# A change to a kernel

A Trainium2 kernel in raw Bass. Each change is traced through the code before it is run; then its result is given, and at the end why.

## The inputs

From the reference program:

~~~python
D_MODEL = 1024
BATCH = 1
SEQ = 256
DEPTH = 1
DEC_BATCH = 8
DEC_SEQ = 8
PAST_LEN = 2048
PAGE_SIZE = 128
D_MIX = D_MODEL
H_A = 4
DK_A = D_MIX // 2 // H_A
DV_A = D_MIX // 2 // H_A
H_B = 4
DV_B = D_MIX // 2 // H_B
DK_B = DV_B // 2
CONV_W = 4
CONV_CH = H_A * (2 * DK_A + DV_A)
CHUNK = 64
N_EXPERTS = 32
TOP_K = 4
D_FF = D_MODEL
SWIGLU_LIMIT = 7.0
SWIGLU_ALPHA = 1.702
MOE_BLOCK = 128
PLE_DIM = 256
EPS = 1e-6
NEG = -1e30
SPLITS = (CONV_CH, H_A * DV_A, H_A, H_A,
          H_B * DK_B, H_B * DK_B, H_B * DV_B, H_B * DV_B, H_B, H_B)
IN_W = sum(SPLITS)
kernel_name = "hymba_gdn_mlstm_moe_ple_step"
~~~

The reference program's inputs, by name, type and shape:

~~~text
x_prompt: float32 [1, 256, 1024]
x_sample: float32 [8, 8, 1024]
p_prompt: float32 [1, 1, 256, 256]
p_sample: float32 [1, 8, 8, 256]
state_conv: float32 [1, 8, 3, 1536]
state_gdn: float32 [1, 8, 4, 128, 128]
state_mlstm_c: float32 [1, 8, 4, 64, 128]
state_mlstm_n: float32 [1, 8, 4, 64]
state_mlstm_m: float32 [1, 8, 4]
norm_attn_g: float32 [1, 1024]
w_in: float32 [1, 1024, 3600]
conv_w: float32 [1, 4, 1536]
gdn_a_log: float32 [1, 4]
gdn_dt_bias: float32 [1, 4]
gdn_norm_g: float32 [1, 128]
mlstm_i_bias: float32 [1, 4]
mlstm_f_bias: float32 [1, 4]
mlstm_norm_g: float32 [1, 512]
w_out: float32 [1, 1024, 1024]
norm_moe_g: float32 [1, 1024]
router_w: float32 [1, 1024, 32]
router_b: float32 [1, 32]
expert_w_gu: float32 [1, 32, 1024, 2048]
expert_b_gu: float32 [1, 32, 2048]
expert_w_down: float32 [1, 32, 1024, 1024]
expert_b_down: float32 [1, 32, 1024]
norm_ple_g: float32 [1, 1024]
ple_gate_w: float32 [1, 1024, 1024]
ple_w: float32 [1, 256, 1024]
final_norm_g: float32 [1024]
~~~

## The kernel

This version passes the check below. Parts that the changes do not touch are left out, as marked.

~~~python
from contextlib import ExitStack
import concourse.bass as bass
from concourse import mybir
F32 = mybir.dt.float32
I32 = mybir.dt.int32
F32R = mybir.dt.float32r
ALU = mybir.AluOpType
ACT = mybir.ActivationFunctionType
AX = mybir.AxisListType.X
P = 128
D = 1024
KD = D // P
FF = 1024
H = 4
DK = 128
DQ = 64
CW = 4
NCH = 12
NSEQ = 8
LS = 8
TP = 256
NTOK = TP + NSEQ * LS
ROWS = [128, 128, 64]
OFF = [0, 128, 256]
NE = 32
TOPK = 4
PLE = 256
EPS = 1e-6
NEG = -1e30
LIMIT = 7.0
ALPHA = 1.702
SL = 64
NOV = 24
NB = NE + NOV
SLOTW = 2048
NGU = 8
NDN = 4
NCK = NGU + NDN
NSLOT = 12
XCW = CW - 1 + TP
XCS = CW - 1 + LS
XC = XCW + NSEQ * XCS
C_Z, C_AB, C_QB, C_VB, C_OB, C_IF = 1536, 2048, 2056, 2568, 3080, 3592
def bc(ap, axis, n):
    v = ap.unsqueeze(axis)
    shape = list(v.shape)
    shape[axis] = n
    return v.to_broadcast(shape)
def build(nc, a, o):
    with ExitStack() as ctx:
        sems = {}
        def sb(name, shape, dt=F32):
            return ctx.enter_context(nc.sbuf_tensor(name, shape, dt))
        def sem(name):
            if name not in sems:
                sems[name] = ctx.enter_context(nc.semaphore(name))
            return sems[name]
        ring = sb("ring", [P, NSLOT * SLOTW])
        X = sb("X", [P, 3, D])
        XS = sb("XS", [P, 3, D])
# ... lines 61 to 65 left out
        SC = sb("SC", [P, 15, H * P])
# ... lines 67 to 70 left out
        before = sb("before", [P, P])
# ... lines 72 to 105 left out
        nst = sb("nst", [P, 4, 3])
# ... lines 107 to 112 left out
        posb = sb("posb", [P, 3, NB])
# ... lines 114 to 118 left out
        MPREV, MCUM, MT, MNEW, DEN, RDEN, EINT, EMT, WL, FT = range(10)
        PB = [ctx.enter_context(nc.psum_tensor(f"bank{i}", [P, 512], F32)) for i in range(8)]
        at = 0
        def take(n):
            nonlocal at
            at += n
            return ring[:, at - n:at]
# ... lines 126 to 130 left out
        S = take(NSEQ * H * DK).rearrange("p (s h v) -> p s h v", s=NSEQ, h=H)
# ... lines 132 to 143 left out
        def buf(i):
            return SC[:, i, :].rearrange("p (h x) -> p h x", h=H)
        xbuf = [xs[:, 512 * i:512 * i + 512].rearrange("p (h x) -> p h x", h=H) for i in range(4)]
        B_DG, B_ED, B_P1, B_O = buf(0), buf(1), buf(2), buf(13)
        B_A = [buf(3), xbuf[0], buf(3)]
        B_T = [buf(4), xbuf[1], buf(4)]
        B_W = [buf(5), xbuf[2], buf(5)]
        B_Y = [buf(6), xbuf[3], buf(6)]
        B_QK = [buf(7), buf(9), buf(7)]
        B_VB = [buf(8), buf(11), buf(8)]
        B_KBG = [None, buf(12), buf(9)]
        B_KD = [buf(10), buf(14), buf(10)]
        B_WT = [None, xbuf[0], qkv[:, 4:8, 256:320]]
        B_VN = [buf(0), buf(0), buf(12)]
        B_ON = [buf(2), buf(2), buf(0)]
        stage = SC[:, 14, :]
        M_DG, M_P, M_S, M_ST, M_KW = buf(2), buf(3), buf(4), buf(5), buf(6)
        M_NUM = scf[:, 7 * 512:7 * 512 + H * 129].rearrange("p (h v) -> p h v", h=H)
        M_N = [buf(10), buf(10), buf(11)]
        DIAG = {"gdn0": 1, "gdn1": 2, "m0": 3, "m1": 4, "gdn2": 5, "m2": 6}
        NLV = [7, 7, 3]
        e_at = 0
        def etake(n):
            nonlocal e_at
            e_at += n
            assert e_at <= 15 * 512
            return scf[:, e_at - n:e_at]
        SEL = etake(3 * SL).rearrange("p (t s) -> p t s", t=3)
        SELG = etake(3 * P).rearrange("p (t h s) -> p t h s", t=3, h=2)
        SELT = etake(3 * P)
# ... lines 174 to 180 left out
        yS = etake(512)
        gT = etake(NTOK)
        mgain = qm[:, :, :].rearrange("p c t -> p (c t)")[:, 0:D]
# ... lines 184 to 200 left out
        def tok_dram(pair, t):
            return pair[0][OFF[t]:OFF[t] + P, :] if t < 2 else pair[1]
# ... lines 203 to 206 left out
        def slot(c):
            return ring[:, c * SLOTW:(c + 1) * SLOTW]
        def pair_cols(m):
            return slice(2 * P * (m // 2) + m % 2, 2 * P * (m // 2 + 1), 2)
        def load_chunk(eng, e, c):
            if c < NGU:
                src, dst = w_gu[e, :, c, :], slot(c)
            else:
                src, dst = w_dn[e, :, c - NGU, :], slot(c)
            eng.dma_start(dst, src).then_inc(sem(f"w_full{c}"), 16)
        def used(b, c):
            if type(b) is int and b == 0:
                return c + 1
            return NCK * b - NDN + c + 1
        GROUPS = [("k", 512), ("q", 0), ("v", 1024), ("qkb", C_QB), ("vb", C_VB), ("z", C_Z), ("ob", C_OB)]
        NG = len(GROUPS)
        PROD = [(g, c) for g in range(NG) for c in range(3 if GROUPS[g][0] == "vb" else 4)]
        CONSTS = {"consts0": 1, "consts1": 2, "consts2": 3}
        ROUTED = {"larg": 1, "member": 2, "gates": 3, "tables": 4}
        TURNED = {"pT_ps": 1, "pos_ps": 2, "gT_ps": 3}
        TAKEN = {"pT": 1, "lexp": 2, "gT": 3}
        block = ctx.enter_context(nc.Block())
        @block.sync
        def _(sp):
# ... lines 231 to 290 left out
            sp.wait_ge(sem("qC_ps"), 2)
            sp.dma_start(mgain, a["norm_moe_g"].to_broadcast([P, D])).then_inc(sem("mgain_in"), 16)
            sp.wait_ge(sem("Cs_done"), 2)
            sp.dma_start(o["c_s"].rearrange("o s (q h) k v -> (h k) (o s q) v", h=2),
# ... lines 295 to 341 left out
            sp.wait_ge(sem("out"), 16 * (1 + NSEQ + 3))
        @block.gpsimd
        def _(pool):
            n = [0]
            def link(ins):
                n[0] += 1
                ins.then_inc(sem("pool_chain"), 1)
                pool.wait_ge(sem("pool_chain"), n[0])
            def keep(ap, pattern, base, cm, fill, op=ALU.is_ge):
                link(nc.gpsimd.affine_select(out=ap, in_=ap, compare_op=op, fill=fill, base=base, pattern=pattern,
                                             channel_multiplier=cm))
            def fill(ap, v):
                link(nc.gpsimd.memset(ap, v))
            fill(ident[:], 0.0)
            keep(ident[:], [[-1, P]], 0, 1, 1.0, ALU.not_equal)
            nc.gpsimd.memset(ones[:], 1.0).then_inc(sem("consts"), 1)
            fill(epsc[:, 0:1], EPS)
            fill(epsc[:, 1:2], float(DK) * EPS)
            fill(mhalf[:], -0.5)
            fill(xc[:, :, 0:CW - 1], 0.0)
            fill(va[:, :, :, DK:DK + 1], 1.0)
            fill(qm[:], 0.0)
            fill(g16[:], 0.0)
            fill(gcb[:], 0.0)
            fill(gto[:], 0.0)
            fill(nst[:], 1.0)
            fill(lg[:], 0.0)
            fill(XS[64:128, 2, :], 0.0)
            nc.gpsimd.memset(ms[:], 0.0).then_inc(sem("consts"), 1)
            def rsqrt(ready, count, done, out, in_):
                pool.wait_ge(sem(ready), count)
                sh = list(in_.shape)
                e = mhalf[0:sh[0], :] if len(sh) == 2 else None
                nc.gpsimd.tensor_tensor(out, in_, e.to_broadcast(sh), ALU.pow).then_inc(sem(done), 1)
            def gain_rows(t):
                R = ROWS[t]
                pool.wait_ge(sem("xs"), 3 + t + 1)
                nc.gpsimd.tensor_tensor(XS[0:R, t, :], XS[0:R, t, :], mgain[0:R, :], ALU.mult).then_inc(sem("XN"), 1)
            rsqrt("ms", 1, "rs", nst[:, 2, :], nst[:, 1, :])
            def segments(ap, cols=False):
                v = ap if cols else ap.rearrange("p (s i) -> p s i", s=NSEQ)
                z = [] if cols else [[0, LS]]
                keep(v, [[-LS, NSEQ]] + z, 0, 1, 0.0)
                keep(v, [[LS, NSEQ]] + z, LS - 1, -1, 0.0)
            fill(upto[:], 1.0)
            keep(upto[:], [[1, P]], 0, -1, 0.0)
            fill(seg_s[:], 1.0)
            segments(seg_s[:])
            fill(inds[:], 1.0)
            segments(inds[:], True)
            link(nc.gpsimd.tensor_tensor(upto_s[:], upto[0:64, 0:64], seg_s[:], ALU.mult))
            fill(before[:], 1.0)
            keep(before[:], [[1, P]], -1, -1, 0.0)
            fill(negU[:], 0.0)
            keep(negU[:], [[1, P]], 0, -1, NEG)
            link(nc.gpsimd.tensor_scalar(negU_s[:], upto_s[:], -1.0, -NEG, ALU.add, ALU.mult))
            fill(negL[:], 0.0)
            keep(negL[:], [[-1, P]], 0, 1, NEG)
            link(nc.gpsimd.tensor_scalar(negL_s[:], seg_s[:], -1.0, -NEG, ALU.add, ALU.mult))
            keep(negL_s[:], [[-1, 64]], 0, 1, NEG)
            fill(lastr[:], 1.0)
# ... lines 403 to 408 left out
            for l in range(7):
# ... lines 410 to 414 left out
                keep(v, [[2 * s, nb], [0, s]], s - 1, -1, 0.0)
            link(nc.gpsimd.iota(iota_i[:], [[1, SL]], base=0, channel_multiplier=0))
            nc.gpsimd.tensor_copy(iota_s[:], iota_i[:]).then_inc(sem("consts"), 1)
            order = [4, 5, 6, 7, 0, 1, 2, 3]
            for i, c in enumerate(order):
                pool.wait_ge(sem("silu"), i + 1)
                if i >= 2:
                    pool.wait_ge(sem("nrm"), i - 1)
                nc.gpsimd.tensor_tensor(SC[:, 4 + i % 2, 0:NTOK], qkv[:, c, :], qkv[:, c, :], ALU.mult).then_inc(sem("sq"), 1)
            for c in range(8):
                pool.wait_ge(sem("szo"), c + 1)
                gain = pcol[:, 72:73] if c < 4 else pcol[:, 69 + c:70 + c]
                nc.gpsimd.tensor_scalar(szo[:, c, :], szo[:, c, :], gain, None, ALU.mult).then_inc(sem("szg"), 1)
            for t in range(3):
                for i in range(2):
                    R = ROWS[t]
                    rsqrt("hms", 2 * t + i + 1, "hrs", ms[0:R, t, 10 + i, :], st[0:R, t, i, :])
            pool.wait_ge(sem("mgain_in"), 16)
            for t in range(3):
                R = ROWS[t]
                rsqrt("ms", 2 + t, "rs", nst[0:R, 2, t:t + 1], nst[0:R, 1, t:t + 1])
                if t > 0:
                    gain_rows(t - 1)
            gain_rows(2)
            for i in range(6):
                t = [0, 1, 2, 0, 1, 2][i]
                rsqrt("ms", 5 + i, "rs", nst[0:ROWS[t], 2, t:t + 1], nst[0:ROWS[t], 1, t:t + 1])
        @block.tensor
        def _(pe):
            mm = nc.tensor.matmul
            turn = nc.tensor.transpose
            def bank(b, R, h, w):
                return PB[b][0:R, h * P:h * P + w]
# ... lines 448 to 456 left out
            def turn_x():
                for t in range(3):
                    R = ROWS[t]
                    pe.wait_ge(sem("xs"), t + 1)
                    for hb in range(2):
                        i = 2 * t + hb
                        if i >= 2:
                            pe.wait_ge(sem("xT"), i - 1)
                        for k in range(4):
                            c = 4 * hb + k
                            last = turn(PB[4 + i % 2][:, k * P:k * P + R], XS[0:R, t, c * P:c * P + P], ident[0:R, 0:R])
                        last.then_inc(sem("xsT"), 1)
            def turn_rows_x(t, banks):
                R = ROWS[t]
                for hb in range(2):
                    for k in range(4):
                        c = 4 * hb + k
                        last = turn(PB[banks[hb]][:, k * P:k * P + R], X[0:R, t, c * P:c * P + P], ident[0:R, 0:R])
                    last.then_inc(sem("xsT"), 1)
# ... lines 476 to 479 left out
            for t in range(3):
                R = ROWS[t]
# ... lines 482 to 502 left out
            def fill(n):
                for _ in range(n):
                    if filled[0] < KD * len(PROD):
                        project(filled[0] // KD, filled[0] % KD)
                        filled[0] += 1
            def norm_pair(p):
                if p == 0:
                    pe.wait_ge(sem("rows_out"), 2)
                for i in (2 * p, 2 * p + 1):
                    pe.wait_ge(sem("sq"), i + 1)
                    if i >= 2:
                        pe.wait_ge(sem("nrm_out"), i - 1)
                    mm(PB[1 + i % 2][:, 0:NTOK], ones[:], SC[:, 4 + i % 2, 0:NTOK], start=True, stop=True).then_inc(sem("nrm"), 1)
# ... lines 516 to 518 left out
            for t in range(3):
                R = ROWS[t]
# ... lines 521 to 554 left out
            def turn_decay(t):
                R = ROWS[t]
                pe.wait_ge(sem("P1"), t + 1)
                for h in range(H):
                    last = turn(bank(5, R, h, R), B_P1[0:R, h, 0:R], ident[0:R, 0:R])
                last.then_inc(sem("A_ps"), 1)
            def invert_y(t, l, b):
                R = ROWS[t]
                for h in range(H):
                    last = mm(bank(b, R, h, R), B_A[t][0:R, h, 0:R], ident[0:R, 0:R] if l == 0 else B_W[t][0:R, h, 0:R],
                              start=True, stop=True)
                last.then_inc(sem("Y_ps"), 1)
            def invert_tw(t, l, b):
                R = ROWS[t]
                Tl = [ident[0:R, 0:R] if l == 0 else B_T[t][0:R, h, 0:R] for h in range(H)]
                if l < NLV[t] - 1:
                    for h in range(H):
                        mm(bank(b, R, h, R), B_Y[t][0:R, h, 0:R], Tl[h], start=True, stop=True)
                for h in range(H):
                    last = mm(bank(b + 1, R, h, R), Tl[h], B_Y[t][0:R, h, 0:R], start=True, stop=True)
                last.then_inc(sem("TW_ps"), 1)
# ... lines 576 to 582 left out
            pe.wait_ge(sem("A"), 1)
# ... lines 584 to 586 left out
            pe.wait_ge(sem("A"), 2)
# ... lines 588 to 600 left out
            def w_out_part(t, i0, i1):
                if i0 == 0:
                    pe.wait_ge(sem("wo_in"), 16)
                    pe.wait_ge(sem("x1"), 2 * t)
                for i in range(i0, i1):
                    n, k = divmod(i, KD)
                    ins = mm(PB[4 - 4 * n][:, :], xT[:, k, OFF[t]:OFF[t] + P], wo[:, k, 512 * n:512 * n + 512],
                             start=(k == 0), stop=(k == KD - 1))
                    if k == KD - 1:
                        ins.then_inc(sem("x1_ps"), 1)
            def router(t):
                R = ROWS[t]
                pe.wait_ge(sem("xT"), 6 + 2 * t + 2)
                for k in range(KD):
                    last = mm(PB[6][0:R, NE * t:NE * t + NE], xT[:, k, OFF[t]:OFF[t] + R], rw[:, k, :],
                              start=(k == 0), stop=(k == KD - 1))
                last.then_inc(sem("lg_ps"), 1)
# ... lines 618 to 625 left out
                    pe.wait_ge(sem("A"), 3)
# ... lines 627 to 683 left out
                pe.wait_ge(sem("on"), t + 1)
# ... lines 685 to 756 left out
            for k in range(KD):
                for n in range(2):
                    last = mm(PB[5][64 * n:64 * n + 64, :], xT[:, k, 256:320], wo[:, k, 512 * n:512 * n + 512],
                              start=(k == 0), stop=(k == KD - 1), skip_group_check=True)
            last.then_inc(sem("x1_ps"), 1)
            pe.wait_ge(sem("rw_in"), 32)
# ... lines 763 to 768 left out
            for t in range(3):
                R = ROWS[t]
# ... lines 771 to 774 left out
            def ple_part(t):
                for n in range(2):
                    for k in range(2):
                        last = mm(PB[3 + 4 * n][0:ROWS[t], :], pT[:, k, OFF[t]:OFF[t] + ROWS[t]], plw[:, k, 512 * n:512 * n + 512],
                                  start=(k == 0), stop=(k == 1))
                    last.then_inc(sem("pw_ps"), 1)
            ple_part(0)
            pe.wait_ge(sem("routed"), ROUTED["member"])
            for t in range(3):
                R = ROWS[t]
                for u in range(t + 1):
                    last = mm(PB[1][0:R, NE * t:NE * t + NE], (before if u == t else ones)[0:ROWS[u], 0:R], t3[0][0:ROWS[u], u, :],
                              start=(u == 0), stop=(u == t))
            for u in range(3):
                last = mm(PB[1][:, 96:96 + NE], ones[0:ROWS[u], :], t3[0][0:ROWS[u], u, :], start=(u == 0), stop=(u == 2))
            last.then_inc(sem("turned"), 1)
            for t in (1, 2):
                pe.wait_ge(sem("pw"), 2 * t)
                ple_part(t)
            pe.wait_ge(sem("pw"), 6)
            def gather(b):
                pe.wait_ge(sem("sel"), b + 1)
                for t in range(3):
                    for h in range(2):
                        last = mm(PB[7][SL * h:SL * h + SL, :], SEL[:, t, :], XS[:, t, 512 * h:512 * h + 512],
                                  start=(t == 0), stop=(t == 2), skip_group_check=True)
                last.then_inc(sem("xrow_ps"), 1)
            def turn_rows(b):
                pe.wait_ge(sem("xrow"), b + 1)
                for j in range(4):
                    last = turn(PB[7][:, P * j:P * j + P], xrow[:, P * j:P * j + P], ident[:, :])
                last.then_inc(sem("xg_ps"), 1)
            def turn_select(b):
                pe.wait_ge(sem("selg"), b + 1)
                pe.wait_ge(sem("up"), b + 1)
                for t in range(3):
                    last = turn(PB[2][:, P * t:P * t + P], SELG[:, t, :, :].rearrange("p h s -> p (h s)"), ident[:, :])
                last.then_inc(sem("selT_ps"), 1)
            def scatter(b, t):
                if t == 0:
                    pe.wait_ge(sem("selT"), b + 1)
                    pe.wait_ge(sem("yS"), b + 1)
                pe.wait_ge(sem("x2"), 6 * b + 2 * t + 1)
                for h in range(2):
                    last = mm(PB[5 + h][:, :], SELT[SL * h:SL * h + SL, P * t:P * t + P], yS[SL * h:SL * h + SL, :],
                              start=True, stop=True)
                last.then_inc(sem("x2_ps"), 1)
            def up_chunk(b, c):
                pe.wait_ge(sem(f"w_full{c}"), 16 * b + 16)
                w = slot(c)
                for j in range(2):
                    for h in range(2):
                        last = mm(PB[j][SL * h:SL * h + SL, :], xg[:, c % 4, c // 4, :], w[:, FF * h + 512 * j:FF * h + 512 * j + 512],
                                  start=(c == 0), stop=(c == NGU - 1), skip_group_check=True)
                last.then_inc(sem("w_used"), 1)
            def down_chunk(b, c, at):
                pe.wait_ge(sem(f"w_full{at}"), 16 * b + (16 if at == c else 32))
                w = slot(at)
                for kk in range(2):
                    for h in range(2):
                        last = mm(PB[4][SL * h:SL * h + SL, :], act_t[:, 2 * (c - NGU) + kk, :], w[:, D * kk + 512 * h:D * kk + 512 * h + 512],
                                  start=(c == NGU and kk == 0), stop=(c == NCK - 1 and kk == 1), skip_group_check=True)
                last.then_inc(sem("w_used"), 1)
            def turn_hidden(b):
                pe.wait_ge(sem("hS"), b + 1)
                if not (type(b) is int and b == 0):
                    pe.wait_ge(sem("selT"), b)
                for m in range(KD):
                    last = turn(PB[2 + m // 4][:, P * (m % 4):P * (m % 4) + P], hS[:, pair_cols(m)], ident[:, :])
                last.then_inc(sem("hT_ps"), 1)
            def down(b):
                pe.wait_ge(sem("act"), b + 1)
                for c in range(NGU, NCK):
                    down_chunk(b, c, c)
            def expert(b, age):
                pe.wait_ge(sem("xg"), b + 1)
                for c in range(NGU):
                    up_chunk(b, c)
                    if age == 0 and c == 2:
                        for t in range(3):
                            last = turn(PB[2][0:NE, OFF[t]:OFF[t] + ROWS[t]], gateb[0:ROWS[t], t, 0:NE], ident[0:ROWS[t], 0:ROWS[t]])
                        last.then_inc(sem("turned"), 1)
                    if age >= 2 and 1 <= c <= 3:
                        scatter(b - 2, c - 1)
                    if c == 4:
                        gather(b + 1)
                    if c == 6:
                        turn_rows(b + 1)
                if age >= 1:
                    turn_select(b - 1)
                    down(b - 1)
                turn_hidden(b)
            pe.wait_ge(sem("XN"), 3)
            gather(0)
            turn_rows(0)
            expert(0, 0)
            expert(1, 1)
            rest = pe.value_load(ntot[0:1, 0:1], min_val=NE - 2, max_val=NB - 3)
            with pe.Fori(0, rest) as i:
                expert(i + 2, 2)
            last_b = rest + 1
            SUMB = [(5, 6), (7, 3), (0, 1)]
            def sum_slots(t, start, stop):
                for h in range(2):
                    last = mm(PB[SUMB[t][h]][0:ROWS[t], :], SELT[SL * h:SL * h + SL, OFF[t]:OFF[t] + ROWS[t]],
                              yS[SL * h:SL * h + SL, :], start=start, stop=stop, skip_group_check=True)
                return last
            def sum_bias(t):
                for n in range(2):
                    mm(PB[SUMB[t][n]][0:ROWS[t], :], gT[0:NE, OFF[t]:OFF[t] + ROWS[t]], bdr[:, 512 * n:512 * n + 512],
                       start=False, stop=False, skip_group_check=True)
            pe.wait_ge(sem("selT"), rest + 1)
            pe.wait_ge(sem("yS"), rest + 1)
            pe.wait_ge(sem("x2"), 6 * rest + 1)
            pe.wait_ge(sem("taken"), TAKEN["gT"])
            pe.wait_ge(sem("bdr_in"), 16)
            for t in (0, 2):
                sum_slots(t, True, False)
                sum_bias(t)
            pe.wait_ge(sem("xg"), last_b + 2)
            pe.wait_ge(sem("up"), last_b + 1)
            sum_slots(1, True, False)
            sum_bias(1)
            turn_select(last_b)
# ... lines 899 to 901 left out
            pe.wait_ge(sem("selT"), last_b + 1)
            pe.wait_ge(sem("yS"), last_b + 1)
            for t in range(3):
                sum_slots(t, False, True).then_inc(sem("x2_ps"), 1)
            def ple_gate(t):
                R = ROWS[t]
                pe.wait_ge(sem("xT"), 12 + 2 * t + 2)
                for n in range(2):
                    for k in range(KD):
                        last = mm(PB[SUMB[t][n]][0:R, :], xT[:, k, OFF[t]:OFF[t] + R], wple[:, k, 512 * n:512 * n + 512],
                                  start=(k == 0), stop=(k == KD - 1))
                    last.then_inc(sem("gate_ps"), 1)
# ... lines 914 to 925 left out
            for k in range(KD):
                for n in range(2):
                    last = mm(PB[0][64 * n:64 * n + 64, :], xT[:, k, 256:320], wple[:, k, 512 * n:512 * n + 512],
                              start=(k == 0), stop=(k == KD - 1), skip_group_check=True)
            last.then_inc(sem("gate_ps"), 2)
        @block.scalar
        def _(act):
            A = nc.scalar.activation
            n = [0]
            def link(ins):
                n[0] += 1
                ins.then_inc(sem("act_chain"), 1)
                act.wait_ge(sem("act_chain"), n[0])
            def squares(t, scratch):
                R = ROWS[t]
                return A(scratch[0:R, :], X[0:R, t, :], ACT.Square, accum_out=nst[0:R, 0, t:t + 1])
            act.wait_ge(sem("consts"), CONSTS["consts1"])
            act.wait_ge(sem("x_in"), 48)
            for t in range(3):
                last = squares(t, XS[:, t, :])
                last.then_inc(sem("ss"), 1)
            act.wait_ge(sem("pcolT"), 1)
            A(pcol[:, :], PB[0][:, 0:77], ACT.Copy).then_inc(sem("pcol"), 1)
            act.wait_ge(sem("rows_used"), 1)
            for w in range(CW - 1):
                last = A(xc[:, :, XCW + w::XCS], PB[1][:, 0:24 * NCH].rearrange("p (c s w) -> p c s w", c=NCH, w=CW - 1)[:, :, :, w],
                         ACT.Copy)
            last.then_inc(sem("rows_out"), 1)
            A(bgu[:].rearrange("p c e -> p (c e)"), PB[2][:, :], ACT.Copy).then_inc(sem("rows_out"), 1)
            act.wait_ge(sem("small_in"), 96)
            act.wait_ge(sem("zabs"), 1)
            link(A(z8[:].rearrange("p t g -> p (t g)"), t8[:].rearrange("p t g -> p (t g)"), ACT.Exp, scale=-1.0))
            A(beta[:], g16[:, :, 4:8], ACT.Exp, scale=-1.0).then_inc(sem("expg"), 1)
            A(coef[:, 0:4], bc16[:, 0:4], ACT.Exp).then_inc(sem("expg"), 1)
            A(z8[:].rearrange("p t g -> p (t g)"), z8[:].rearrange("p t g -> p (t g)"), ACT.Ln, bias=ones[:, 0:1])\
                .then_inc(sem("expg"), 1)
            def seqs(ap, c):
                return ap
            def proj_out(j):
# ... lines 965 to 968 left out
                if name in ("k", "q", "v"):
                    ch = {"q": 0, "k": 4, "v": 8}[name] + c
                    A(xc[:, ch, CW - 1:XCW], src[:, 0:TP], ACT.Copy)
                    last = A(xc[:, ch, XCW:XC].rearrange("p (s x) -> p s x", s=NSEQ)[:, :, CW - 1:XCS],
                             src[:, TP:NTOK].rearrange("p (s x) -> p s x", s=NSEQ), ACT.Copy)
                elif name == "qkb" and c < 2:
                    A(qm[0:64, 2 * c, :], src[0:64, 0:NTOK], ACT.Copy, scale=DQ ** -0.5)
                    last = A(qm[64:128, 2 * c + 1, :], src[64:128, 0:NTOK], ACT.Copy, scale=DQ ** -0.5)
                elif name == "qkb":
                    last = A(kp[:, c - 2, :], src[:, 0:NTOK], ACT.Copy)
                elif name == "vb":
                    R = ROWS[c]
                    last = A(va[0:R, c, :, 0:DK], src[0:R, :].rearrange("p (h v) -> p h v", h=H), ACT.Copy)
                elif name == "z":
                    act.wait_ge(sem("proj"), j + 1)
# ... lines 984 to 992 left out
            def silu(i):
                ch = (4 + i) if i < 4 else (i - 4 if i < 8 else i)
                act.wait_ge(sem("conv"), i + 1)
                src = scf[:, 512 * (i % 2):512 * (i % 2) + XC]
                A(qkv[:, ch, 0:TP], src[:, 0:TP], ACT.Silu)
                A(qkv[:, ch, TP:NTOK].rearrange("p (s x) -> p s x", s=NSEQ),
                  src[:, XCW:XC].rearrange("p (s x) -> p s x", s=NSEQ)[:, :, 0:LS], ACT.Silu).then_inc(sem("silu"), 1)
            def roots(p):
                for i in (2 * p, 2 * p + 1):
                    act.wait_ge(sem("nrm"), i + 1)
                    if i >= 2:
                        act.wait_ge(sem("qkn"), i - 1)
                    q = i >= 4
                    A(SC[:, 2 + i % 2, 0:NTOK], PB[1 + i % 2][:, 0:NTOK], ACT.Sqrt, bias=epsc[:, 1:2] if q else epsc[:, 0:1],
                      scale=float(DK) if q else 1.0).then_inc(sem("nrm_out"), 1)
            def decay(t):
                R = ROWS[t]
                act.wait_ge(sem("edarg"), t + 1)
                A(B_ED[0:R, :, 0:R], B_ED[0:R, :, 0:R], ACT.Exp).then_inc(sem("ed"), 1)
            for j in range(len(PROD)):
# ... lines 1013 to 1026 left out
                if j == 13:
                    act.wait_ge(sem("silu"), NCH)
                    act.wait_ge(sem("conv"), NCH)
                    for c in range(3):
                        act.wait_ge(sem("cnewT"), 4 * c + 4)
                        A(crow[0:27, 512 * c:512 * c + 512], PB[3 + c][0:27, :], ACT.Copy).then_inc(sem("crow"), 4)
            for t in range(3):
                R = ROWS[t]
                if t == 2:
                    decay(2)
                act.wait_ge(sem("marg"), t + 1)
                A(ms[0:R, t, EINT:EMT + 1, :], ms[0:R, t, EINT:EMT + 1, :], ACT.Exp).then_inc(sem("mexp"), 1)
                A(M_P[0:R, :, 0:R], M_P[0:R, :, 0:R], ACT.Exp).then_inc(sem("pexp"), 1)
                act.wait_ge(sem("warg"), t + 1)
                A(ms[0:R, t, WL:FT + 1, :], ms[0:R, t, WL:FT + 1, :], ACT.Exp).then_inc(sem("wexp"), 1)
            def scale_rows(t):
                R = ROWS[t]
                act.wait_ge(sem("rs"), 1 + t + 1)
                A(XS[0:R, t, :], X[0:R, t, :], ACT.Copy, scale=nst[0:R, 2, t:t + 1]).then_inc(sem("xs"), 1)
            act.wait_ge(sem("dC_ps"), 4)
            for t in range(2):
                act.wait_ge(sem("x1"), 2 * t + 2)
                squares(t, XS[:, t, :]).then_inc(sem("ss"), 1)
            for t in range(2):
                scale_rows(t)
            act.wait_ge(sem("x1"), 6)
            squares(2, XS[:, 2, :]).then_inc(sem("ss"), 1)
            scale_rows(2)
            act.wait_ge(sem("turned"), TURNED["pT_ps"])
            for k in range(2):
                last = A(pT[:, k, :], PB[3 + 2 * k][:, 0:NTOK], ACT.Copy)
            last.then_inc(sem("taken"), 1)
            def ple_out(t):
                for n in range(2):
                    act.wait_ge(sem("pw_ps"), 2 * t + n + 1)
                    A(pw[t][0:ROWS[t], 512 * n:512 * n + 512], PB[3 + 4 * n][0:ROWS[t], :], ACT.Copy).then_inc(sem("pw"), 1)
            ple_out(0)
            act.wait_ge(sem("routed"), ROUTED["larg"])
# ... lines 1065 to 1067 left out
            def take_rows(b):
                act.wait_ge(sem("xrow_ps"), b + 1)
                A(xrow, PB[7][:, :], ACT.Copy).then_inc(sem("xrow"), 1)
            def take_gathered(b):
                act.wait_ge(sem("xg_ps"), b + 1)
                A(xg.rearrange("p j h s -> p (j h s)"), PB[7][:, :], ACT.Copy).then_inc(sem("xg"), 1)
            def take_hidden(b):
                act.wait_ge(sem("w_used"), used(b, NGU - 1))
                A(hS[:, 0:512], PB[0][:, :], ACT.Copy)
                A(hS[:, 512:1024], PB[1][:, :], ACT.Copy).then_inc(sem("hS"), 1)
            def take_select(b):
                act.wait_ge(sem("selT_ps"), b + 1)
                A(SELT, PB[2][:, 0:3 * P], ACT.Copy).then_inc(sem("selT"), 1)
            def take_y(b):
                act.wait_ge(sem("w_used"), used(b + 1, NCK - 1))
                A(yS, PB[4][:, :], ACT.Copy).then_inc(sem("yS"), 1)
            def gate(b):
                act.wait_ge(sem("gt"), b + 1)
                A(sg, gt, ACT.Sigmoid, scale=ALPHA).then_inc(sem("sig"), 1)
            def expert(b, age):
                if age >= 1:
                    gate(b - 1)
                if age == 0:
                    act.wait_ge(sem("turned"), TURNED["gT_ps"])
                    A(gT[0:NE, :], PB[2][0:NE, 0:NTOK], ACT.Copy).then_inc(sem("taken"), 1)
                take_rows(b + 1)
                take_hidden(b)
                take_gathered(b + 1)
                if age >= 1:
                    take_select(b - 1)
                    take_y(b - 1)
# ... lines 1099 to 1108 left out
            act.wait_ge(sem("w_used"), NCK * last_b + NCK)
            A(yS, PB[4][:, :], ACT.Copy).then_inc(sem("yS"), 1)
            SUMB = [(5, 6), (7, 3), (0, 0)]
            for t in range(3):
                act.wait_ge(sem("x1"), 6 + 2 * t + 2)
                squares(t, XS[:, t, :]).then_inc(sem("ss"), 1)
            for i in range(6):
                t, m = i // 2, i % 2
                R = ROWS[t]
# ... lines 1118 to 1121 left out
                r0 = 64 if i == 5 else 0
                A(gsc[i % 2][0:R, :], PB[SUMB[t][m]][r0:r0 + R, :], ACT.Sigmoid, scale=nst[0:R, 2, t:t + 1]).then_inc(sem("gate"), 1)
                if m == 1:
                    act.wait_ge(sem("x3"), i + 1)
                    squares(t, XS[:, t, :]).then_inc(sem("ss"), 1)
        @block.vector
        def _(dve):
            V = nc.vector
            n = [0]
            def link(ins):
                n[0] += 1
                ins.then_inc(sem("dve_chain"), 1)
                dve.wait_ge(sem("dve_chain"), n[0])
            def tell(ins, name, by=1):
                ins.then_inc(sem(name), by)
            def norm():
                dve.wait_ge(sem("ss"), 3)
                tell(V.tensor_scalar(nst[:, 1, :], nst[:, 0, :], 1.0 / D, EPS, ALU.mult, ALU.add), "ms")
                dve.wait_ge(sem("rs"), 1)
                for t in range(3):
                    R = ROWS[t]
                    tell(V.tensor_scalar(XS[0:R, t, :], X[0:R, t, :], nst[0:R, 2, t:t + 1], None, ALU.mult), "xs")
            def mean_square(i, t):
                R = ROWS[t]
                dve.wait_ge(sem("ss"), i)
                tell(V.tensor_scalar(nst[0:R, 1, t:t + 1], nst[0:R, 0, t:t + 1], 1.0 / D, EPS, ALU.mult, ALU.add), "ms")
            def xT_out(nth, t, gain, banks):
                R = ROWS[t]
                for hb in range(2):
                    dve.wait_ge(sem("xsT"), 6 * nth + 2 * t + hb + 1)
                    src = PB[banks[hb]][:, :].rearrange("p (k x) -> p k x", k=4)[:, :, 0:R]
                    tell(V.tensor_tensor(xT[:, 4 * hb:4 * hb + 4, OFF[t]:OFF[t] + R], src,
                                         bc(pcol[:, gain + 4 * hb:gain + 4 * hb + 4], 2, R), ALU.mult), "xT")
            def add_attention(t):
                for n in range(2):
                    dve.wait_ge(sem("x1_ps"), 2 * t + n + 1)
                    dst = X[:, t, 512 * n:512 * n + 512]
                    tell(V.tensor_tensor(dst, dst, PB[4 - 4 * n][:, :], ALU.add), "x1")
            norm()
            dve.wait_ge(sem("pcol"), 1)
# ... lines 1162 to 1181 left out
            L = XC - (CW - 1)
            def unit_length(p):
                for i in (2 * p, 2 * p + 1):
                    ch = 4 + i if i < 4 else i - 4
                    dve.wait_ge(sem("nrm_out"), i + 1)
                    r = SC[:, 2 + i % 2, 0:NTOK]
                    link(V.reciprocal(r, r))
                    tell(V.tensor_tensor(qkv[:, ch, :], qkv[:, ch, :], r, ALU.mult), "qkn")
            for i in range(12):
                if i == 2:
                    dve.wait_ge(sem("cum"), 1)
                    for dst, c in ((gcb, 0), (gto, 32)):
                        V.tensor_copy(dst[:, 0:2, :].rearrange("p t g -> p (t g)"), PB[0][:, c:c + 16])
                        last = V.tensor_copy(dst[0:64, 2, :], PB[0][0:64, c + 16:c + 24])
# ... lines 1196 to 1225 left out
            def prepare(t):
                R = ROWS[t]
                nU = negU[:] if t < 2 else negU_s[:]
                def ps(b, w):
                    return PB[b][0:R, :].rearrange("p (h x) -> p h x", h=H)[:, :, 0:w]
# ... lines 1231 to 1248 left out
                tell(V.tensor_tensor(B_A[t][0:R, :, 0:R], ps(5, R), bc(beta[0:R, t, :], 2, R), ALU.mult), "A")
            def invert_y(t, l, n, b):
                R = ROWS[t]
                dve.wait_ge(sem("Y_ps"), n)
                src = PB[b][0:R, :].rearrange("p (h x) -> p h x", h=H)[:, :, 0:R]
                tell(V.tensor_tensor(B_Y[t][0:R, :, 0:R], src, bc(lvl[0:R, l, 0:R], 1, H), ALU.mult), "Y")
            def invert_tw(t, l, n, b):
                R = ROWS[t]
                dve.wait_ge(sem("TW_ps"), n)
                src = [PB[b + i][0:R, :].rearrange("p (h x) -> p h x", h=H)[:, :, 0:R] for i in range(2)]
                old = [bc(ident[0:R, 0:R], 1, H)] * 2 if l == 0 else [B_T[t][0:R, :, 0:R], B_W[t][0:R, :, 0:R]]
                if l < NLV[t] - 1:
                    V.tensor_tensor(B_T[t][0:R, :, 0:R], old[0], src[0], ALU.subtract)
                tell(V.tensor_tensor(B_W[t][0:R, :, 0:R], old[1], src[1], ALU.subtract), "TW")
# ... lines 1263 to 1269 left out
            for t in range(3):
# ... lines 1271 to 1273 left out
                def ps(b, w, R=R):
                    return PB[b][0:R, :].rearrange("p (h x) -> p h x", h=H)[:, :, 0:w]
# ... lines 1276 to 1316 left out
                def head_norm(src, scratch, out, i):
                    link(V.tensor_tensor(scratch[0:R, :, :], src, src, ALU.mult))
                    link(V.tensor_reduce(st[0:R, t, i, :], scratch[0:R, :, :], AX, ALU.add))
                    tell(V.tensor_scalar(st[0:R, t, i, :], st[0:R, t, i, :], 1.0 / DK, EPS, ALU.mult, ALU.add), "hms")
                    dve.wait_ge(sem("hrs"), 2 * t + i + 1)
                    return V.tensor_tensor(out[0:R, :, :], src, bc(ms[0:R, t, 10 + i, :], 2, DK), ALU.mult)
# ... lines 1323 to 1380 left out
                for q in range(2):
                    dst = M_NUM[0:R, 2 * q:2 * q + 2, :]
                    src = PB[1 + q][0:R, 0:258].rearrange("p (h v) -> p h v", h=2)
                    if t == 0:
                        ins = V.tensor_copy(dst, src)
                    else:
                        if t == 1:
                            link(V.tensor_tensor(dst, PB[3 + q][0:R, 0:258].rearrange("p (h v) -> p h v", h=2),
                                                 bc(ms[0:R, t, EINT, 2 * q:2 * q + 2], 2, DK + 1), ALU.mult))
                        ins = V.tensor_tensor(dst, dst, src, ALU.add)
                    link(ins)
                link(V.scalar_tensor_tensor(m(DEN), M_NUM[0:R, :, DK], -1.0, M_NUM[0:R, :, DK], ALU.mult, ALU.max))
# ... lines 1393 to 1430 left out
            for m2 in range(2):
                dst = X[0:64, 2, 512 * m2:512 * m2 + 512]
                tell(V.tensor_tensor(dst, dst, PB[5][64 * m2:64 * m2 + 64, :], ALU.add), "x1")
            xT_out(1, 2, 8, (1, 2))
            mean_square(6, 2)
# ... lines 1436 to 1438 left out
            for t in range(3):
                R = ROWS[t]
                ins = V.scalar_tensor_tensor(lg[0:R, t, :], PB[6][0:R, NE * t:NE * t + NE], nst[0:R, 2, t:t + 1], rbias[0:R, :],
                                             ALU.mult, ALU.add)
            link(ins)
# ... lines 1444 to 1446 left out
            M_, E_, GT, EQ, INC = t3[0], t3[1], t3[2], t3[3], t3[4]
# ... lines 1448 to 1451 left out
            for t in range(3):
                ins = V.tensor_tensor_scan(INC[:, t, :], ones[:, 0:NE], EQ[:, t, :], 0.0, ALU.mult, ALU.add)
            link(V.tensor_reduce(c4, GT, AX, ALU.add))
            link(V.tensor_scalar(c4, c4, -1.0, float(TOPK), ALU.mult, ALU.add))
            link(V.tensor_tensor(INC, INC, bc(c4, 2, NE), ALU.is_le))
            link(V.tensor_tensor(EQ, EQ, INC, ALU.mult))
            tell(V.tensor_tensor(M_, GT, EQ, ALU.add), "routed")
            dve.wait_ge(sem("routed"), ROUTED["member"])
            dve.wait_ge(sem("taken"), TAKEN["lexp"])
            link(V.tensor_tensor(E_, E_, M_, ALU.mult))
            link(V.tensor_reduce(c5, E_, AX, ALU.add))
            link(V.reciprocal(c5, c5))
            tell(V.tensor_tensor(gateb[:, :, 0:NE], E_, bc(c5, 2, NE), ALU.mult), "routed")
            dve.wait_ge(sem("routed"), ROUTED["gates"])
            dve.wait_ge(sem("turned"), TURNED["pos_ps"])
            link(V.scalar_tensor_tensor(posb[:, 0:2, 0:NE], PB[1][:, 0:64].rearrange("p (t e) -> p t e", t=2), 1.0, M_[:, 0:2, :],
                                        ALU.add, ALU.mult))
            link(V.scalar_tensor_tensor(posb[0:64, 2, 0:NE], PB[1][0:64, 64:96], 1.0, M_[0:64, 2, :], ALU.add, ALU.mult))
            link(V.memset(posb[64:128, 2, 0:NE], 0.0))
            link(V.tensor_scalar(posb[:, :, 0:NE], posb[:, :, 0:NE], -1.0, None, ALU.add))
            cnt, nov, cum, first = t1[0], t1[1], t1[2], t1[3]
            link(V.tensor_copy(cnt, PB[1][:, 96:96 + NE]))
            def select(b):
                if not (type(b) is int and b == 0):
                    dve.wait_ge(sem("xrow_ps"), b)
                for t in range(3):
                    ins = V.tensor_scalar(SEL[:, t, :], iota_s[:], posb[:, t, bass.ds(b, 1)], None, ALU.is_equal)
                tell(ins, "sel")
            def select_gated(b):
                if not (type(b) is int and b == 0):
                    dve.wait_ge(sem("selT_ps"), b)
                for t in range(3):
                    ins = V.tensor_scalar(SELG[:, t, :, :], bc(iota_s[:], 1, 2), posb[:, t, bass.ds(b, 1)], gateb[:, t, bass.ds(b, 1)],
                                          ALU.is_equal, ALU.mult)
                tell(ins, "selg")
            def add_y(b, t):
                R = ROWS[t]
                dve.wait_ge(sem("x2_ps"), 3 * b + t + 1)
                for h in range(2):
                    dst = X[0:R, t, 512 * h:512 * h + 512]
                    V.tensor_tensor(dst, dst, PB[5 + h][0:R, :], ALU.add).then_inc(sem("x2"), 1)
            def hidden(b):
                e = b if type(b) is int else dve.value_load(etab[0:1, bass.ds(b, 1)], min_val=0, max_val=NE - 1)
                def biased(out, h, c0):
                    for i in range(2):
                        ins = V.tensor_tensor(out[:, 4 * i:4 * i + 4, :],
                                              PB[2 + i][:, :].rearrange("p (k h s) -> p k h s", k=4, h=2)[:, :, h, :],
                                              bgu[:, c0 + 4 * i:c0 + 4 * i + 4, bass.ds(e, 1)].to_broadcast([P, 4, SL]), ALU.add)
                    return ins
                dve.wait_ge(sem("hT_ps"), b + 1)
                biased(gt, 0, 0).then_inc(sem("lp"), 1)
                dve.wait_ge(sem("lp"), 5 * b + 1)
                V.tensor_scalar(gt, gt, LIMIT, None, ALU.min).then_inc(sem("gt"), 1)
                biased(ut, 1, 8).then_inc(sem("lp"), 1)
                dve.wait_ge(sem("lp"), 5 * b + 2)
                V.nop().then_inc(sem("up"), 1)
                V.tensor_scalar(ut, ut, LIMIT, -LIMIT, ALU.min, ALU.max).then_inc(sem("lp"), 1)
                dve.wait_ge(sem("lp"), 5 * b + 3)
                dve.wait_ge(sem("gt"), b + 1)
                V.scalar_tensor_tensor(ut, ut, 1.0, gt, ALU.add, ALU.mult).then_inc(sem("lp"), 1)
                dve.wait_ge(sem("lp"), 5 * b + 4)
                dve.wait_ge(sem("sig"), b + 1)
                V.tensor_tensor(act_t, ut, sg, ALU.mult).then_inc(sem("act"), 1)
                V.nop().then_inc(sem("lp"), 1)
            def expert(b, age):
                select(b + 1)
                if age >= 1:
                    hidden(b - 1)
                    select_gated(b - 1)
                if age >= 2:
                    for t in range(3):
                        add_y(b - 2, t)
            V.nop().then_inc(sem("x2"), 1)
            select(0)
            expert(0, 0)
            link(V.tensor_scalar(nov, cnt, float(SL), None, ALU.is_gt))
            for k in range(2, -(-NTOK // SL)):
                link(V.scalar_tensor_tensor(nov, cnt, float(SL * k), nov, ALU.is_gt, ALU.add))
            link(V.tensor_tensor_scan(cum, ones[:, 0:NE], nov, 0.0, ALU.mult, ALU.add))
            link(V.tensor_tensor(first, cum, nov, ALU.subtract))
# ... lines 1532 to 1539 left out
            link(V.tensor_tensor(sj, iota_s[:, 0:NOV], fj, ALU.subtract))
            link(V.tensor_scalar(sj, sj, float(SL), float(SL), ALU.mult, ALU.add))
            for t in range(3):
                for src, dst in ((posb, posb), (gateb, gateb)):
                    link(V.tensor_tensor(tb[1], tb[0], bc(src[:, t, 0:NE], 1, NOV), ALU.mult))
                    link(V.tensor_reduce(dst[:, t, NE:NB], tb[1], AX, ALU.add))
                link(V.tensor_tensor(posb[:, t, NE:NB], posb[:, t, NE:NB], sj, ALU.subtract))
            V.tensor_copy(etabf[:, 0:NE], iota_s[:, 0:NE])
            link(V.tensor_scalar(etabf[:, NE:NB], ej, float(NE - 1), None, ALU.min))
# ... lines 1549 to 1557 left out
            SUMB = [(5, 6), (7, 3), (0, 1)]
            def add_last(t):
                R = ROWS[t]
                dve.wait_ge(sem("x2_ps"), 3 * rest + t + 1)
                for n in range(2):
                    dst = X[0:R, t, 512 * n:512 * n + 512]
                    tell(V.tensor_tensor(dst, dst, PB[SUMB[t][n]][0:R, :], ALU.add), "x1")
            add_last(0)
            add_last(1)
# ... lines 1567 to 1572 left out
            for i in range(6):
                t, m2 = i // 2, i % 2
                R = ROWS[t]
                dve.wait_ge(sem("gate"), i + 1)
                dve.wait_ge(sem("pw"), i + 1)
                link(V.tensor_tensor(gsc[i % 2][0:R, :], gsc[i % 2][0:R, :], pw[t][0:R, 512 * m2:512 * m2 + 512], ALU.mult))
                dst = X[0:R, t, 512 * m2:512 * m2 + 512]
                tell(V.tensor_tensor(dst, dst, gsc[i % 2][0:R, :], ALU.add), "x3")
                if m2 == 1:
                    mean_square(9 + t + 1, t)
                    dve.wait_ge(sem("rs"), 7 + t + 1)
                    dve.wait_ge(sem("fgain_in"), 16)
                    tell(V.scalar_tensor_tensor(X[0:R, t, :], X[0:R, t, :], nst[0:R, 2, t:t + 1], fgain[0:R, :],
                                                ALU.mult, ALU.mult), "y_ready")
_INS = ["x_prompt", "x_sample", "p_prompt", "p_sample", "state_conv", "state_gdn", "state_mlstm_c", "state_mlstm_n",
# ... lines 1588 to 1590 left out
_OUTS = [("y_p", (1, TP, D)), ("y_s", (NSEQ, LS, D)), ("conv_p", (1, 1, CW - 1, NCH * P)), ("gdn_p", (1, 1, H, DK, DK)),
# ... lines 1592 to 1594 left out
def kernel(**inputs):
# ... lines 1596 to 1598 left out
    from concourse.bass_utils import run_bass_kernel_spmd as _run
    nc = _bacc.Bacc("TRN2", target_bir_lowering=False, num_devices=1)
    arrays, a, o = {}, {}, {}
    for name in _INS:
        v = _np.ascontiguousarray(inputs[name])
        arrays[f"in_{name}"] = v
        a[name] = nc.dram_tensor(f"in_{name}", v.shape, _mybir.dt.from_np(v.dtype), kind="ExternalInput").ap()
    for name, shape in _OUTS:
        o[name] = nc.dram_tensor(f"out_{name}", shape, _mybir.dt.float32, kind="ExternalOutput").ap()
# ... lines 1608 to 1611 left out
~~~

## The check

Each version is built for the chip and then run in the instruction-level simulator with its race detector on. The run must end, and the outputs must be finite and agree with the reference within bounds. A version can fail by a data race, a semaphore race, a deadlock, NaN or inf, wrong values, a read of memory that it has not written, or a refusal by the build. The simulator fills memory that was never written with NaN and refuses most reads of bytes that still belong to an earlier tile.

## Change 1, to the kernel above

~~~diff
--- before.py
+++ after.py
@@ -366,7 +366,6 @@
             fill(gto[:], 0.0)
             fill(nst[:], 1.0)
             fill(lg[:], 0.0)
-            fill(XS[64:128, 2, :], 0.0)
             nc.gpsimd.memset(ms[:], 0.0).then_inc(sem("consts"), 1)
             def rsqrt(ready, count, done, out, in_):
                 pool.wait_ge(sem(ready), count)
@@ -374,9 +373,8 @@
                 e = mhalf[0:sh[0], :] if len(sh) == 2 else None
                 nc.gpsimd.tensor_tensor(out, in_, e.to_broadcast(sh), ALU.pow).then_inc(sem(done), 1)
             def gain_rows(t):
-                R = ROWS[t]
                 pool.wait_ge(sem("xs"), 3 + t + 1)
-                nc.gpsimd.tensor_tensor(XS[0:R, t, :], XS[0:R, t, :], mgain[0:R, :], ALU.mult).then_inc(sem("XN"), 1)
+                nc.gpsimd.tensor_tensor(XS[:, t, :], XS[:, t, :], mgain[:, :], ALU.mult).then_inc(sem("XN"), 1)
             rsqrt("ms", 1, "rs", nst[:, 2, :], nst[:, 1, :])
             def segments(ap, cols=False):
                 v = ap if cols else ap.rearrange("p (s i) -> p s i", s=NSEQ)
@@ -794,10 +792,16 @@
             pe.wait_ge(sem("pw"), 6)
             def gather(b):
                 pe.wait_ge(sem("sel"), b + 1)
-                for t in range(3):
+                for t in range(2):
                     for h in range(2):
-                        last = mm(PB[7][SL * h:SL * h + SL, :], SEL[:, t, :], XS[:, t, 512 * h:512 * h + 512],
-                                  start=(t == 0), stop=(t == 2), skip_group_check=True)
+                        mm(PB[7][SL * h:SL * h + SL, :], SEL[:, t, :], XS[:, t, 512 * h:512 * h + 512],
+                           start=(t == 0), stop=False, skip_group_check=True)
+                for d in range(2):
+                    for h in range(2):
+                        r = (h + d) % 2
+                        last = mm(PB[7][SL * h:SL * h + SL, 256 * r:256 * r + 256], SEL[64 * r:64 * r + 64, 2, :],
+                                  XS[64 * r:64 * r + 64, 2, 512 * h + 256 * r:512 * h + 256 * r + 256],
+                                  start=False, stop=True, skip_group_check=True)
                 last.then_inc(sem("xrow_ps"), 1)
             def turn_rows(b):
                 pe.wait_ge(sem("xrow"), b + 1)
@@ -814,10 +818,17 @@
                 if t == 0:
                     pe.wait_ge(sem("selT"), b + 1)
                     pe.wait_ge(sem("yS"), b + 1)
-                pe.wait_ge(sem("x2"), 6 * b + 2 * t + 1)
-                for h in range(2):
-                    last = mm(PB[5 + h][:, :], SELT[SL * h:SL * h + SL, P * t:P * t + P], yS[SL * h:SL * h + SL, :],
-                              start=True, stop=True)
+                if t < 2:
+                    pe.wait_ge(sem("x2"), 6 * b + 2 * t + 1)
+                for d in range(2 if t == 2 else 1):
+                    for h in range(2):
+                        r = (h + d) % 2
+                        if t < 2:
+                            last = mm(PB[5 + h][:, :], SELT[SL * h:SL * h + SL, P * t:P * t + P], yS[SL * h:SL * h + SL, :],
+                                      start=True, stop=True)
+                        else:
+                            last = mm(PB[5 + h][64 * r:64 * r + 64, 0:256], SELT[SL * h:SL * h + SL, 256:320],
+                                      yS[SL * h:SL * h + SL, 256 * r:256 * r + 256], start=True, stop=True, skip_group_check=True)
                 last.then_inc(sem("x2_ps"), 1)
             def up_chunk(b, c):
                 pe.wait_ge(sem(f"w_full{c}"), 16 * b + 16)
@@ -849,16 +860,18 @@
             def expert(b, age):
                 pe.wait_ge(sem("xg"), b + 1)
                 for c in range(NGU):
+                    if age >= 2 and c == 4:
+                        pe.wait_ge(sem("x2"), 6 * (b - 2) + 5)
                     up_chunk(b, c)
                     if age == 0 and c == 2:
                         for t in range(3):
                             last = turn(PB[2][0:NE, OFF[t]:OFF[t] + ROWS[t]], gateb[0:ROWS[t], t, 0:NE], ident[0:ROWS[t], 0:ROWS[t]])
                         last.then_inc(sem("turned"), 1)
-                    if age >= 2 and 1 <= c <= 3:
-                        scatter(b - 2, c - 1)
-                    if c == 4:
+                    if age >= 2 and c in (1, 2, 4):
+                        scatter(b - 2, c // 2 if c > 1 else 0)
+                    if c == 5:
                         gather(b + 1)
-                    if c == 6:
+                    if c == 7:
                         turn_rows(b + 1)
                 if age >= 1:
                     turn_select(b - 1)
@@ -1042,6 +1055,8 @@
             def scale_rows(t):
                 R = ROWS[t]
                 act.wait_ge(sem("rs"), 1 + t + 1)
+                if t == 2:
+                    A(XS[64:128, 2, :], X[0:64, 2, :], ACT.Copy, scale=nst[0:64, 2, 2:3])
                 A(XS[0:R, t, :], X[0:R, t, :], ACT.Copy, scale=nst[0:R, 2, t:t + 1]).then_inc(sem("xs"), 1)
             act.wait_ge(sem("dC_ps"), 4)
             for t in range(2):
@@ -1467,7 +1482,7 @@
             link(V.scalar_tensor_tensor(posb[:, 0:2, 0:NE], PB[1][:, 0:64].rearrange("p (t e) -> p t e", t=2), 1.0, M_[:, 0:2, :],
                                         ALU.add, ALU.mult))
             link(V.scalar_tensor_tensor(posb[0:64, 2, 0:NE], PB[1][0:64, 64:96], 1.0, M_[0:64, 2, :], ALU.add, ALU.mult))
-            link(V.memset(posb[64:128, 2, 0:NE], 0.0))
+            link(V.scalar_tensor_tensor(posb[64:128, 2, 0:NE], PB[1][0:64, 64:96], 1.0, M_[0:64, 2, :], ALU.add, ALU.mult))
             link(V.tensor_scalar(posb[:, :, 0:NE], posb[:, :, 0:NE], -1.0, None, ALU.add))
             cnt, nov, cum, first = t1[0], t1[1], t1[2], t1[3]
             link(V.tensor_copy(cnt, PB[1][:, 96:96 + NE]))
@@ -1488,8 +1503,14 @@
                 R = ROWS[t]
                 dve.wait_ge(sem("x2_ps"), 3 * b + t + 1)
                 for h in range(2):
-                    dst = X[0:R, t, 512 * h:512 * h + 512]
-                    V.tensor_tensor(dst, dst, PB[5 + h][0:R, :], ALU.add).then_inc(sem("x2"), 1)
+                    if t < 2:
+                        dst = X[0:R, t, 512 * h:512 * h + 512]
+                        ins = V.tensor_tensor(dst, dst, PB[5 + h][0:R, :], ALU.add)
+                    else:
+                        for r in range(2):
+                            dst = X[0:64, 2, 512 * h + 256 * r:512 * h + 256 * r + 256]
+                            ins = V.tensor_tensor(dst, dst, PB[5 + h][64 * r:64 * r + 64, 0:256], ALU.add)
+                    ins.then_inc(sem("x2"), 1)
             def hidden(b):
                 e = b if type(b) is int else dve.value_load(etab[0:1, bass.ds(b, 1)], min_val=0, max_val=NE - 1)
                 def biased(out, h, c0):
~~~

### Trace

1. The hunks in order.
 - Pool: `fill(XS[64:128, 2, :], 0.0)` goes.
 - Pool `gain_rows`: 128 rows of `XS` and `mgain` for every t.
 - PE `gather`: the t=2 term becomes four K=64, N=256 matmuls into `PB[7]`.
 - PE `scatter`: the t=2 term becomes four M=64, N=256 matmuls into `PB[5]`, `PB[6]`, and its `x2` wait leaves.
 - PE `expert`: an `x2` wait before chunk 4; scatters at c = 1, 2, 4; gather at 5; `turn_rows` at 7.
 - ACT `scale_rows(2)`: an added copy into `XS[64:128, 2, :]`.
 - DVE: `posb[64:128, 2, 0:NE]` is computed, no longer set to zero.
 - DVE `add_y`: t=2 becomes four adds of 256 columns.

2. Removed fill. Does anything read `XS[64:128, 2, :]` before a write? `norm`, `turn_x` and `squares` stop at `0:R` = 64 there, and the four `xbuf` views cover columns 0 to 2047 of `xs` (its definition is left out). The printed readers of the upper half are `gain_rows(2)` and `gather`. `link` counts its own calls, so `pool_chain` stays consistent, and `consts` keeps its increments.

3. New writer: `A(XS[64:128, 2, :], X[0:64, 2, :], ACT.Copy, scale=nst[0:64, 2, 2:3])`. Input and scale start at partition 0, output at 64; the Trainium skill's ScalarE page gives no rule against a shifted output, and the passing code shifts the other way with `PB[...][r0:r0 + R]`. It follows the wait `rs` >= 4. It carries no increment; the next ACT instruction increments `xs` to 6. ScalarE is strict FIFO, and `take_hidden` likewise signals two writes by the second. `gain_rows(2)` waits `xs` >= 6, so both halves are written. `mgain` is loaded to all 128 partitions. `gather(0)` waits `XN` >= 3. Closed.

4. `posb[64:128, 2]`: the operands are PSUM `PB[1][0:64, 64:96]` and SBUF `M_[0:64, 2, :]`, so one PSUM input and one SBUF input. The VectorE hang in the Trainium skill's Vector page needs two SBUF inputs in different quadrants, so it does not apply. The link and the `TURNED["pos_ps"]` wait precede it. The upper half then equals the lower, including the following -1 and the overflow columns, provided the left-out `tb` and `sj` are equal in all partitions, as the other token rows need too.

5. Consequence: `SELG[64:128, 2]` was zero and now can be nonzero, multiplied by `gateb` rows that come from `lg` zeros. Does it reach a result? `turn_select` puts those rows into `SELT` columns 320 to 383. `scatter` t=2 now reads `SELT[..., 256:320]`, and `sum_slots(2)` reads `OFF` 256 plus 64 columns. Neither reads 320 upward. The zeroed `lg` gives four ties chosen and finite gates, and the old code multiplied those same gates by zero, so a NaN there would have shown already. Closed.

6. `gather` arithmetic. Terms t=0,1 cover all 512 columns with K=128, with `start=True` at t=0 on each h's own quadrants. For t=2, (h, r) runs (0,0), (1,1), (0,1), (1,0). Each adds `SEL[64r..]`ᵀ times `XS[64r.., 2, 512h+256r..]` to `PB[7][64h.., 256r..]`. Every (h, column half) is hit once, from one of two equal copies of the tokens. With `start=False`, the bits set at t=0 make it accumulate. lhsT and rhs share start partition 64r; output partitions start at 64h. Values are right.

7. Do two row tiles write one bank × quadrant of `PB[7]` at once? (0,0) and (0,1) share quadrants 0-1 with row tiles 0 and 64. The Trainium skill's PSUM page makes that an error when simultaneous. The neighbours (0,0) and (1,1) are in different quadrants, which the page measures as clean for different engines; its row-tile measurement is per bank × quadrant too, though the quoted AWS guide forbids the whole bank. (0,1) follows (1,1) on the same rows: the TensorE page says LDWEIGHTS overlaps in-flight MATMULs only with a different row group, with a background-buffer exception elsewhere, and MATMULs complete in order. So (0,1) most likely starts after (1,1), hence after (0,0). The same holds for (1,0) after (0,1). Residual risk, not a certain fault. `last` completes last, so `xrow_ps` covers all.

8. `scatter` t=2: row tile 64h always writes bank 5+h, so different row tiles have different banks. Output `PB[5 + h][64r.., 0:256]` uses `yS[64h.., 256r..]`, that is, model columns 512h+256r. `add_y` reads the same slice into `X[0:64, 2, 512h+256r..]`. Each start clears only its own quadrants. The add's SBUF operand starts at 0 and its PSUM one at 0 or 64, as in the passing `PB[5][64 * m2:...]` add.

9. `x2` counts. The nop gives 1. Each h still gives one increment after both r adds, so 2 per t and 6 per block. For block 0: scatter 0 waits 1, scatter 1 waits 3, and the moved wait before chunk 4 is 6·0+5 = 5, which `add_y(0,1)` supplies. For b=5 it is 6·3+5 = 23, after 19 and 21. The last loop trip has the same pattern; `PE` then waits 6·rest+1, met by all six increments of block rest-1. `scatter(·, 2)` follows the wait on the same queue. The unmarked r=0 add precedes the marked r=1 add on strict FIFO, and the next block's `x2` wait covers it. No bank 5/6 overwrite.

10. Can the earlier wait deadlock? DVE reaches `add_y(b-2, 1)` after `select(b+1)`, `hidden(b-1)`, `select_gated(b-1)`. These need `xrow_ps` b+1 and `hT_ps` b, both from the previous PE trip, `sig` from ACT `gate(b-1)` at the start of its trip, and `selT_ps` b-1. ACT ended its previous trip on `down(b-2)`, already issued. None needs chunk 4 of trip b. `scatter` index: c=1 gives 0, c=2 gives 1, c=4 gives 2.

11. Moved gather. At c=5 `gather(b+1)` writes `PB[7]`, whose old data `take_gathered(b)` read before `xg` >= b+1, waited at the trip's start. ACT does `take_rows(b+1)` then `take_hidden(b)`, which needs chunk 7; PE issues chunk 7 before `turn_rows(b+1)` waits on `xrow`. No cycle. `w_used` order is unchanged, so weight loads and `used(b, c)` hold (most of the sync block is left out).

12. Weighing. Values, counts, first writes and orders close. The riskiest access is the pair of row tiles in `PB[7]` of `gather`; it closes on the `r = (h + d) % 2` order, which keeps neighbours in different quadrants and puts the same rows between the two writers of one quadrant. If it fails, a bank conflict is the likeliest form. The forecast is a pass.

Verdict before the run: it passes the check (chance of passing: 80 in 100).

### Result

The version failed with a data race.

~~~text
PsumBankConflict: PSUM bank conflict (core 0): PE WRITE(bank7) and the earlier PE WRITE(bank7) both use PSUM bank 7, partitions 0-31, and nothing orders them: the earlier instruction is PE instruction #920 and engine PE is only synchronized with PE instructions through #915. PSUM collision: two Tensor Engine matmuls from different row tiles (stationary operands at SBUF partitions 0 and 64, tiling mode 64x64) write the same PSUM bank quadrant (partitions 0-63 and 0-63) without ordering. The PE array runs different row tiles of one tiling mode concurrently; on trn2 this is NRT error 1004 (PSUM_COLLISION) at 4 or more fp32 columns per matmul and silently wrong sums at 1-2 columns.
Prior Instruction I-1684 :  PE Matmult out=[dt.float32@bank7_set:[[512, 64], [1, 256]]] in=[dt.float32@XS_set+2048:[[3072, 64], [1, 256]], dt.float32@SC_set+128:[[7680, 64], [1, 64]]] start_tensor_calc=False stop_tensor_calc=True tile_size=(64, 64) tile_position=(0, 0) 
Current Instruction I-1686 :  PE Matmult out=[dt.float32@bank7_set+256:[[512, 64], [1, 256]]] in=[dt.float32@XS_set+198912:[[3072, 64], [1, 256]], dt.float32@SC_set+491648:[[7680, 64], [1, 64]]] start_tensor_calc=False stop_tensor_calc=True tile_size=(64, 64) tile_position=(64, 0) 
~~~

## Trying a fix

Step 7 found this: I-1684 is (h, r) = (0,0) and I-1686 is (0,1), row tiles 0 and 64 on `bank7` partitions 0-63. Queue order through (1,1) does not order them. The second `d` round needs a completion wait on both writers of the first.

~~~diff
--- before.py
+++ after.py
@@ -798,4 +798,6 @@
                            start=(t == 0), stop=False, skip_group_check=True)
                 for d in range(2):
+                    if d == 1:
+                        pe.wait_ge(sem("xrow_half"), 2 * b + 2)
                     for h in range(2):
                         r = (h + d) % 2
@@ -803,4 +805,6 @@
                                   XS[64 * r:64 * r + 64, 2, 512 * h + 256 * r:512 * h + 256 * r + 256],
                                   start=False, stop=True, skip_group_check=True)
+                        if d == 0:
+                            last.then_inc(sem("xrow_half"), 1)
                 last.then_inc(sem("xrow_ps"), 1)
             def turn_rows(b):
~~~

Both first-round matmuls increment `xrow_half`, so gather b waits for 2b+2 before either quadrant pair changes row tile. The calls run b = 0, 1, 2 onward without a gap, and later increments follow the wait on the PE queue. The wait depends only on issued matmuls, so no cycle arises. `scatter` keeps each row tile in its own bank. The remaining risk is a later fault that this stop hid, likely a small one. Chance of passing: 86 in 100.

The patched version passed the check.

The run confirms that the race is gone and that no other fault stops the check; the patched version was not run on a chip. The patch cures the fault: both first-round writers complete before either quadrant pair gets its other row tile, which closes (1,1) against (1,0) too. It gives up letting the second round follow the first without a wait, and keeps the rest of the change. By the check's rule per quadrant, no further printed place needs it. The pairs within each round, (0,0) with (1,1) and (0,1) with (1,0), still write bank 7 from different row tiles with no wait between them, in different quadrants. The guide that the PSUM page quotes forbids the whole bank, while the page's row-tile measurement is for a shared quadrant.

## Why change 1 failed

The deciding rule is in the message and in the PSUM page's row-tile measurement: different row tiles of one tiling mode may not write one quadrant of one bank at the same time, software must order them, and disjoint columns do not help. Before the change each `gather` matmul took all 128 rows, so there was only one row tile, and the zeros in `XS[64:128, 2, :]` kept the upper rows from adding anything. A chip is exposed: if the two matmuls overlap, the page gives error 1004 at this width of 256 columns. Whether they do overlap with the (1,1) matmul between them was not tried here.

The trace in hindsight. Step 7 went wrong. It found the exact pair, "(0,0) and (0,1) share quadrants 0-1 with row tiles 0 and 64", then played it down to a residual risk with "(0,1) most likely starts after (1,1), hence after (0,0)". That took a rule about when LDWEIGHTS may be pulled ahead, one with a stated background-buffer exception, and ordered completion, as grounds that the writes do not overlap. Its next sentence, "The same holds for (1,0) after (0,1)", is false even before that: (0,1) takes rows 64-127 and (1,0) takes rows 0-63, so they are not on the same rows. (1,1) and (1,0) share quadrants 2-3 of `PB[7]` with row tiles 64 and 0, and nothing ordered them either. The TensorE page says concurrent row tiles start about 4 ns apart, and the PSUM page leaves the ordering to software. The failing `gather` has no wait among its four split matmuls, which was enough to see the fault. Step 12 repeated the error by closing the risk on `r = (h + d) % 2`.

Step 8 holds: in `scatter` each row tile 64h keeps its own bank 5+h, and the patched version passes with those lines unchanged.

To carry over. When matmuls run on different row tiles of one tiling mode, such as those at partitions 0 and 64, list the banks and quadrants that each writes. Where two different row tiles share a quadrant of one bank, order them by a wait on the completion of the first, or give each row tile its own bank; TensorE queue order and an interleaved matmul do not count.
